# A change to a kernel

A Trainium2 kernel in raw Bass. Each change is traced through the code before it is run; then its result is given, and at the end why.

## The inputs

From the reference program:

~~~python
D_MODEL = 1024
BATCH = 1
SEQ = 1024
DEPTH = 1
HEAD_DIM = 64
GRID_W = 64
N_MEM = 256
NA_HEADS = 6
NA_WIN_ROWS = 8
NA_WIN_COLS = 16
ML_HEADS = 4
ML_CHUNK = 64
GDN_HEADS = 6
GDN_CHUNK = 64
CONV_K = 5
N_DIR = 2
XA_HEADS = 4
XA_HEAD_DIM = D_MODEL // XA_HEADS
D_FF = 4 * D_MODEL
NA_WIDTH = NA_HEADS * HEAD_DIM
ML_WIDTH = ML_HEADS * HEAD_DIM
GDN_WIDTH = GDN_HEADS * HEAD_DIM
D_MIX = NA_WIDTH + ML_WIDTH + GDN_WIDTH
EPS = 1e-6
IN_SIZES = (NA_WIDTH, NA_WIDTH, NA_WIDTH,
            ML_WIDTH, ML_WIDTH, ML_WIDTH, ML_WIDTH, N_DIR * ML_HEADS, N_DIR * ML_HEADS,
            GDN_WIDTH, GDN_WIDTH, GDN_WIDTH, GDN_WIDTH, N_DIR * GDN_HEADS, N_DIR * GDN_HEADS)
IN_OFFSETS = tuple(int(o) for o in np.cumsum(IN_SIZES)[:-1])
P_IN = int(sum(IN_SIZES))
CHUNK = 64
Q_BLOCK = 128
PLE_DIM = 256
FOX_HEADS = 8
FOX_HEAD_DIM = 64
FOX_WIDTH = FOX_HEADS * FOX_HEAD_DIM
RWKV_HEADS = 8
RWKV_HEAD_DIM = 64
RWKV_WIDTH = RWKV_HEADS * RWKV_HEAD_DIM
DECAY_LORA = 64
def setup_inputs(seed=0):
    out = dict(first_inputs(seed))
    for name, value in second_inputs(seed + 1).items():
        if name != "x":
            out[name + "_2"] = value
    return out
def setup_inputs(seed=0):
    import zlib
    import numpy as np
    out = dict(_drawn_inputs(seed))
    spreads = {}
    factors = {'na_rel_bias': 6.281,
     'ml_i_bias': 5.462,
     'norm_xa_w': 4.864,
     'norm_mem_w': 3.556,
     'k_k_2': 2.744,
     'gn_g_2': 4.445,
     'gn_b_2': 23.249,
     'g_ple_2': 200.0,
     'g_ffn_2': 3.393,
     'conv_b_2': 3.298,
     'p_2': 8.0,
     'w_ple_gate_2': 8.0,
     'w_ple_up_2': 8.0}
    for name, (base, spread) in spreads.items():
        noise = np.random.default_rng([zlib.crc32(name.encode()), seed]).standard_normal(out[name].shape)
        drawn = base * np.exp(spread * noise) if base else spread * noise
        out[name] = jnp.asarray(drawn.astype(out[name].dtype))
    for name, factor in factors.items():
        out[name] = (out[name] * factor).astype(out[name].dtype)
    return out
~~~

## The kernel

This version passes the check below. Parts that the changes do not touch are left out, as marked.

~~~python
import math
from contextlib import ExitStack
import numpy as np
import concourse.bass as bass
from concourse import mybir
F32 = mybir.dt.float32
F32R = mybir.dt.float32r
ALU = mybir.AluOpType
ACT = mybir.ActivationFunctionType
AX = mybir.AxisListType
T = 1024
LEVELS = [2, 4, 8, 16, 32]
# ... lines 13 to 16 left out
    out, at, col = [], {}, 0
# ... lines 18 to 21 left out
        at[name] = (col, a.shape[1])
# ... lines 23 to 56 left out
    at, col = {}, 0
    for n, w in PARAM_NAMES + [("gq", 1), ("gk", 1), ("gates", 5), ("gdn_a", 12), ("gdn_dt", 12)]:
        at[n] = col
        col += w
    return at, col
def weight_order():
# ... lines 63 to 68 left out
    for c0, n in ((1408, 256), (1408, 256), (1152, 256), (1664, 256), (0, 384), (384, 384), (1920, 256)):
        yield from cols("w_in", c0, n)
# ... lines 71 to 76 stand in the diff
    yield from cols("w_ff1", 0, 4096)
    for g in range(16):
# ... lines 79 to 85 left out
    for g in range(12):
        if g < 11:
            yield from cols("w_up_2", 256 * g, 256)
            yield from cols("w_up_2", 2816 + 256 * g, 256)
        if g:
# ... lines 91 to 97 stand in the diff
    def up(self):
        self.n += 1
        return self.sem, self.step
    def at(self, i):
        return self.sem, (self.base + i + 1) * self.step
    def last(self):
        return self.sem, self.n * self.step
# ... lines 105 to 109 left out
        at = self.spot.get(ring, 0)
        self.spot[ring] = at + 1
        b = ring[at % len(ring)]
        assert key not in self.of, key
# ... lines 114 to 126 left out
    def filled(self, key):
        b, n = self.of[key]
        return self.full[b], n + 1
    def empty(self, key):
        return self.free[self.of[key][0]], 1
    def emptied(self, key):
        b, n = self.of[key]
        return self.free[b], n + 1
class Tile:
    def __init__(self, key, j, nk, b, m, half, f, hf, a, first, last):
        self.key, self.seg, self.j, self.nk, self.b, self.m = key, key[0], j, nk, b, m
        self.half, self.f, self.hf, self.a, self.first, self.last = half, f, hf, a, first, last
# ... lines 139 to 143 left out
        self.seg, self.js, n = seg, js, len(js)
        self.order = [(w, m - (w == "22")) for m in range(n + 1) for w in self.TURN]
        self.order = [(w, m) for w, m in self.order if 0 <= m < n]
        self.at = {x: i for i, x in enumerate(self.order)}
# ... lines 148 to 182 left out
def program(nc, D, out, S):
    cat = constants()[1]
    pat, pn = param_columns()
    pe, ve, ac, po, sp = nc.tensor, nc.vector, nc.scalar, nc.gpsimd, nc.sync
    with ExitStack() as ctx:
# ... lines 188 to 196 left out
        def dma_sig(name):
            return sig(name, 16)
        def stage_over(first):
            for s in sigs[first:]:
                over[s.step].append((s.n, s.sem))
# ... lines 202 to 209 left out
        RR = place("root", 2760, 1024)
        WR = [place(f"wraw{i}", 4152 + 2048 * i, 2048) for i in range(2)]
        WH = [place(f"whi{i}", 8248 + 2048 * i, 2048, F32R) for i in range(2)]
        WL = [place(f"wlo{i}", 12344 + 2048 * i, 2048, F32R) for i in range(2)]
# ... lines 214 to 224 left out
        X0, H0, Y0, F0 = 0, 8192, 16384, 24576
        def R(off, n, p0=0, p1=128):
            if off < H0:
                return XR[p0:p1, off:off + n]
            return BF[p0:p1, off - H0:off - H0 + n]
        def hp(k, n=8):
            return HH[:, k * T:(k + 1) * T], HH[:, (n + k) * T:(n + k + 1) * T]
        def gp(g, k):
            o = (g % 2) * 4 * T
            return GG[:, o + k * T:o + (k + 1) * T], GG[:, o + (2 + k) * T:o + (3 + k) * T]
# ... lines 235 to 242 left out
        def xk(k):
            return XR[:, k * T:(k + 1) * T]
# ... lines 245 to 251 left out
        bk = Banks(PS, [sem(f"bank_filled{b}") for b in range(8)], [sem(f"bank_emptied{b}") for b in range(8)])
# ... lines 253 to 255 left out
        vo, ao, go = sig("vector_own_step"), sig("scalar_own_step"), sig("pool_own_step")
# ... lines 257 to 262 left out
        lhi, llo = sig("part_high"), sig("part_low")
# ... lines 264 to 268 left out
        def meet():
            for s in sigs:
                if s.step == 16 and s.covered < s.n:
                    sp.wait_ge(*s.last())
# ... lines 273 to 283 left out
        wend, raw_read = {}, {}
# ... lines 285 to 287 left out
        def wtile(name, r0, nk, c0, n):
            j = w_at[0]
            assert order[j] == (name, r0, nk, c0, n), (order[j], name, r0, nk, c0, n)
            w_at[0] += 1
            return j
# ... lines 293 to 296 left out
        def wview(t, j):
            nk, n = order[j][2], order[j][4]
            return t[j % 2][:, 0:nk * n].rearrange("p (k c) -> p k c", k=nk)
        def sp_load(e, upto):
            while loaded[0] < min(upto, len(order)):
                j = loaded[0]
                loaded[0] += 1
                name, r0, nk, c0, n = order[j]
                if j >= 2:
                    e.wait_ge(*(raw_read[j - 2] if j - 2 in by_blocks else (s_wlo, nth(j - 2))))
                parts = ((c0[0], 0, 32), (c0[1], 32, n - 32)) if isinstance(c0, tuple) else ((c0, 0, n),)
                for c, to, m in parts:
                    src = D[name][r0:r0 + 128 * nk, c:c + m].rearrange("(k p) c -> p k c", p=128)
                    e.dma_start(wview(WR, j)[:, :, to:to + m], src).then_inc(s_wld[j % 2], 16)
                landed[j % 2] += 16 * len(parts)
        def ac_cut(e, upto):
            while cut_a[0] < min(upto, len(order)):
                j = cut_a[0]
                cut_a[0] += 1
                if j in by_blocks:
                    continue
                m = order[j][2] * order[j][4]
                e.wait_ge(*w_landed(j))
                if j >= 2:
                    e.wait_ge(*wend[j - 2])
                e.activation(WH[j % 2][:, 0:m], WR[j % 2][:, 0:m], ACT.Copy).then_inc(s_whi, 1)
        def ve_cut(e, upto):
            while cut_v[0] < min(upto, len(order)):
                j = cut_v[0]
                cut_v[0] += 1
                if j in by_blocks:
                    continue
                m = order[j][2] * order[j][4]
                e.wait_ge(s_whi, nth(j))
                e.tensor_tensor(WL[j % 2][:, 0:m], WR[j % 2][:, 0:m], WH[j % 2][:, 0:m].bitcast(F32),
                                ALU.subtract).then_inc(s_wlo, 1)
        def fm(seg, name, c0, cols, nk=8, r0=0, tok=T, wmax=256, mcols=None):
            half, tiles = min(512, tok), []
            for a in range(0, cols, wmax):
                n = min(wmax, cols - a)
                j = wtile(name, r0, nk, c0 + a, n)
                bs = range(0, mcols or n, 128)
                for b in bs:
                    for hf in range(tok // half):
                        f = (a + b) // 128
                        tiles.append(Tile((seg, f, hf), j, nk, b, min(128, n - b), half, f, hf, a,
                                          b == 0 and hf == 0, b == bs[-1] and hf == tok // half - 1))
            return tiles
# ... lines 345 to 352 left out
        def pe_fm(e, t, x, ready=None, ring=None, side=None, at=()):
            ps = bk.take(t.key, ring or RING)
            wh, wl = wview(WH, t.j), wview(WL, t.j)
            sl, c = slice(t.hf * t.half, (t.hf + 1) * t.half), slice(t.b, t.b + t.m)
            o = ps[0:t.m, 0:t.half]
            if t.first:
                e.wait_ge(s_wlo, nth(t.j))
            e.wait_ge(*bk.room(t.key))
            for k in range(t.nk):
                if ready:
                    e.wait_ge(*ready(k))
                xh, xl = x(k)
                e.matmul(o, wh[:, k, c], xh[:, sl], start=(k == 0), stop=False)
                e.matmul(o, wl[:, k, c], xh[:, sl], start=False, stop=False)
                m = e.matmul(o, wh[:, k, c], xl[:, sl], start=False, stop=(k == t.nk - 1))
                if k == t.nk - 1:
                    m.then_inc(*bk.fill(t.key))
                if k in at:
                    next(side)
            if t.last:
                wend[t.j] = bk.filled(t.key)
# ... lines 374 to 434 left out
        def ve_block_low(e, q, i):
            w, n = q.order[i]
            hi, lo = slot_of(q, w)
# ... lines 438 to 530 left out
        def parts_ready(q, hf):
            return lambda k: z_lo.at(piece(q, PIECES[q].index((k, hf) if (k, hf) in PIECES[q] else (k, None))))
        def span(hf):
            return slice(0, T) if hf is None else slice(512 * hf, 512 * hf + 512)
# ... lines 535 to 543 left out
        def pe_last(e, q, tiles, x, feats=range(8)):
# ... lines 545 to 561 left out
        def pe_first_steps(e, tiles, x, ready, feats=None, side=None, at=None, ring=None):
# ... lines 563 to 663 left out
        def a1():
# ... lines 665 to 667 left out
            raw = [AF[:, 4 * T + 1028 * j:4 * T + 1028 * (j + 1)] for j in range(3)]
# ... lines 669 to 685 left out
            late = fm("na_q", "w_in", 0, 384) + fm("na_k", "w_in", 384, 384) + fm("ml_o", "w_in", 1920, 256)
            js = [wtile("w_in", 512 * b, 4, 768, 384) for b in range(2)]
# ... lines 688 to 790 left out
            def ac_gates(e):
                yield from rest(3)
                for hf in range(2):
                    n = no["gates", 0, hf]
                    e.wait_ge(*s_o[n % 4].at(n // 4))
                for j, r in enumerate((rI, rF)):
                    e.dma_start(r, S["ml_if"][j].rearrange("d h t -> h d t")).then_inc(*ml_in.up())
                yield from rest(2)
                e.wait_ge(*ml_in.at(1))
                for s in cout:
                    e.wait_ge(*s.last())
                e.activation(rS, rF, ACT.Abs).then_inc(*ao.up())
                yield
                e.wait_ge(*ao.last())
                e.activation(rS, rS, ACT.Exp, scale=-1.0).then_inc(*ao.up())
                yield
                e.wait_ge(*ao.last())
                e.activation(rS, rS, ACT.Ln, bias=ONE[0:4, :]).then_inc(*ml_log.up())
                yield from rest(10)
                e.wait_ge(*ml_exps.at(0))
                e.activation(R(colT + 320, 192), R(colT + 320, 192), ACT.Exp).then_inc(*ao.up())
                e.activation(smC, smC, ACT.Exp, scale=-1.0).then_inc(*ml_coef.up())
                yield
            def ve_gates(e):
# ... lines 815 to 854 left out
            def pe_gates(e):
                yield from rest(14)
                ps = bk.take("ml_cols", MLR)
                e.wait_ge(*ml_rows.at(0))
                e.wait_ge(*bk.room("ml_cols"))
                for q, rr in enumerate((rI, rM, rS)):
                    for d in range(2):
                        for c in range(8):
                            o = ((q * 2 + d) * 8 + c) * 4
                            m = e.transpose(ps[:, o:o + 4], rr[:, d, c * 128:(c + 1) * 128], C("ident", 0, 4)[:, 0:4])
                m.then_inc(*bk.fill("ml_cols"))
                pv = bk.take("ml_ends", MLR)[:, 0:64].rearrange("p (d h c) -> p d h c", d=2, h=4)
                e.wait_ge(*bk.room("ml_ends"))
                for d in range(2):
                    for h in range(4):
                        m = e.matmul(pv[:, d, h, :], C("ident", 0, 4)[:, h:h + 1].to_broadcast([4, 128]),
                                     rM[:, d, (0 if d else 127):T:128], start=True, stop=True)
                m.then_inc(*bk.fill("ml_ends"))
                yield
            def at(base, q, g, c):
                return R(base + q * T + c * 128, 128, 64 * g, 64 * g + 64)
# ... lines 876 to 1092 left out
            def pe_a1(e):
# ... lines 1094 to 1114 left out
                together(tiles(early + late), beside())
            def ve_a1(e):
# ... lines 1117 to 1121 left out
                ve_cut(e, 1)
                for k in range(8):
                    e.wait_ge(*lhi.at(k))
                    e.tensor_tensor(mp(k)[1], mk(k), mp(k)[0].bitcast(F32), ALU.subtract).then_inc(*llo.up())
# ... lines 1126 to 1132 left out
                for t in conved:
                    if t.first:
                        ve_cut(e, t.j + 2)
                    if t.hf == 1:
                        a, x, g = acc[t.f % 2], raw[t.f % 3], sgb[t.f % 2]
# ... lines 1138 to 1146 left out
                        e.tensor_tensor(g, a, g, ALU.mult).then_inc(*csil.up())
                def tiles(part):
# ... lines 1149 to 1154 stand in the diff
                    yield from ve_heads(e)
                together(tiles(early + late), beside())
            def ac_a1(e):
                e.dma_start(AF[:, 7 * T:9 * T].rearrange("p (k t) -> p k t", k=8),
                            D["memT"].rearrange("(k p) t -> p k t", p=128)).then_inc(*s_mem.up())
                e.dma_start(CB[:, :], D["consts"]).then_inc(*s_const.up())
                e.dma_start(PB[:, :], D["params"]).then_inc(*s_const.up())
                xt = D["xT"].rearrange("(k p) t -> p k t", p=128)
# ... lines 1163 to 1169 left out
                ac_cut(e, 1)
                for k in range(8):
                    e.wait_ge(*rn.at(k))
                    e.activation(mp(k)[0], mk(k), ACT.Copy).then_inc(*lhi.up())
                for n, t in enumerate(memory):
                    ac_evacuate(e, t)
                    if n < 4:
                        e.wait_ge(*s_xin[n].at(0))
                        for q in range(4 * n, 4 * n + 4):
                            ac_square(e, q, sqb[q % 4], xk(q // 2)[:, (q % 2) * 512:(q % 2 + 1) * 512], 7, 4)
                    elif n == 4:
                        ac_root(e, "rms", rstd, 512, 2)
                    elif n < 13:
                        ac_high_of(e, n - 5, bufs, 8)
                for t in conved:
                    if t.first:
                        ac_cut(e, t.j + 2)
                    x, g = raw[t.f % 3], sgb[t.f % 2]
# ... lines 1188 to 1192 left out
                    e.activation(x[:, 2 + 512 * t.hf:514 + 512 * t.hf], bk[t.key], ACT.Copy).then_inc(*bk.empty(t.key))
                    if t.hf == 1:
# ... lines 1195 to 1197 left out
                        e.activation(g, acc[t.f % 2], ACT.Sigmoid).then_inc(*csig.up())
                        e.wait_ge(*csil.at(t.f))
                        e.dma_start(S["gd_qkv"][t.f * 128:(t.f + 1) * 128, :], g).then_inc(*cout[t.f % 2].up())
                def tiles(part):
# ... lines 1202 to 1207 stand in the diff
                    yield from ac_heads(e)
                together(tiles(early + late), beside())
# ... lines 1210 to 1219 left out
            def sp_a1(e):
                sp_load(e, late[-1].j + 3)
            pe_a1(pe), ve_a1(ve), ac_a1(ac), po_a1(po), sp_a1(sp)
# ... lines 1223 to 1235 left out
        nab = dict(q=Y0, k=Y0 + T, v=Y0 + 2 * T, vs=Y0 + 3 * T, BI=Y0 + 4 * T, PX=Y0 + 4 * T + 960, TB=Y0 + 4 * T + 1984,
                   YO=Y0 + 4 * T + 3008)
# ... lines 1238 to 1335 left out
        def ac_na(e, stats):
            PX, TB = nab["PX"], nab["TB"]
            for p in range(3):
                for _ in range(NA_REST + 1):
                    yield
                for r in range(18):
# ... lines 1342 to 1348 left out
                    if r < 16:
                        e.wait_ge(*na_rec.at(u))
                        e.activation(lg, lg, ACT.Copy, scale=sm[:, 2:3]).then_inc(*na_prob.up())
                    if 1 <= r < 17:
# ... lines 1353 to 1356 left out
                        e.activation(R(TB + (r - 1) % 2 * 512, 512), bk[key], ACT.Copy).then_inc(*bk.empty(key))
# ... lines 1358 to 1360 left out
        def sp_na(e, late):
            qT, kT, vT, vS, PX, YO = (nab[n] for n in ("q", "k", "v", "vs", "PX", "YO"))
            rel = D["rel"].tensor
            for p in range(3):
# ... lines 1365 to 1376 left out
                for h in range(2):
                    e.wait_ge(*bk.emptied(("na_y", p, h)))
                    e.dma_start(S["y"][p * 128:(p + 1) * 128, h * 512:(h + 1) * 512], R(YO, 512)).then_inc(*na_out.up())
                    if p == 2 and h == 0:
                        late(e)
        def gdn():
# ... lines 1383 to 1387 left out
            EGJ = g96[7].rearrange("p (k g q) -> p k g q", k=16, g=2)
            ESJ = g96[10].rearrange("p (k d q) -> p k d q", k=16, d=2)
# ... lines 1390 to 1395 stand in the diff
                for j in range(3):
                    e.dma_start(R(QKV + 3 * j * T, 3 * T).rearrange("p (k t) -> p k t", k=3),
                                S["gd_qkv"][384 * j:384 * (j + 1), :].rearrange("(k p) t -> p k t", p=128)).then_inc(*gd_in[j].up())
            def pe_unit_row(e, f):
                for hf in range(2):
                    ps = bk.take(("gd_un", f, hf), ALL)
                    e.wait_ge(*un_squared[f % 2].at(f // 2))
                    e.wait_ge(*bk.room(("gd_un", f, hf)))
# ... lines 1404 to 1415 stand in the diff
                e.wait_ge(*bk.room("gd_sums"))
                for d in range(2):
# ... lines 1418 to 1421 left out
                m.then_inc(*bk.fill("gd_cum"))
                for j in range(3):
# ... lines 1424 to 1439 stand in the diff
                e.scalar_tensor_tensor(g3[GG], g3[GG], -1.0, g96[GC][:, 0:12].unsqueeze(1).to_broadcast([128, 8, 12]),
                                       ALU.mult, ALU.mult).then_inc(*gd_decay.up())
                for f in (1, 3, 5):
# ... lines 1443 to 1454 stand in the diff
                    e.tensor_tensor(src, src, un_rt[f], ALU.mult).then_inc(*un_done.up())
# ... lines 1456 to 1469 left out
            def ac_gates(e):
                e.wait_ge(*bk.emptied("gd_gates"))
                e.activation(g96[BE], g96[BE], ACT.Sigmoid).then_inc(*ao.up())
# ... lines 1473 to 1479 left out
                for f in (0, 2, 4):
                    e.wait_ge(*gd_in[f // 3].at(0))
# ... lines 1482 to 1491 left out
                e.wait_ge(*bk.emptied("gd_sums"))
# ... lines 1493 to 1499 stand in the diff
                    ps = bk.take(("gd_turn", n), RING)
                    e.wait_ge(*(un_done.at(5) if f0 == 3 else gd_in[2].at(0)))
# ... lines 1502 to 1510 left out
            def ac_turn(e):
                for n, (i, dst, f0) in enumerate(turns):
                    if n % 2:
                        e.wait_ge(*bk.filled(("gd_turn", n)))
                        e.activation(R(dst + i * 384, 384), bk["gd_turn", n][:, 0:384], ACT.Copy).then_inc(*bk.empty(("gd_turn", n)))
            pe_turn(pe), ve_turn(ve), ac_turn(ac)
# ... lines 1517 to 1523 left out
            ve.memset(R(ST, 384), 0.0).then_inc(*vo.up())
# ... lines 1525 to 1631 left out
                m.then_inc(*bk.fill(("gd_w", n)))
                yield
# ... lines 1634 to 1639 stand in the diff
                yield
                yield
# ... lines 1642 to 1674 left out
                    yield
                yield
# ... lines 1677 to 1682 stand in the diff
                if s >= 2:
                    e.wait_ge(*bk.filled(("gd_o", 2 * s - 3)))
# ... lines 1685 to 1695 left out
                for c in range(2):
                    h = (64 * c, 64 * c + 64)
                    e.activation(R(Us[s % 2][1 - c if d else c], 384, *h), bk[key][h[0]:h[1], 0:384],
                                 ACT.Copy).then_inc(*(bk.empty(key) if c else ao.up()))
                e.wait_ge(*bk.filled(("gd_w", n)))
                e.activation(halves(R(wks[d][s % 2], 384)), bk.pair(("gd_w", n))[:, :, 0:192], ACT.Copy).then_inc(*bk.empty(("gd_w", n)))
# ... lines 1702 to 1833 left out
            def late(e):
# ... lines 1835 to 1878 left out
        hn_sq, hn_sum, hn_root, hn_done = sig("heads_squared"), sig("heads_summed"), sig("heads_root"), sig("heads_normed")
        z_in, y_in = dma_sig("gd_z_in"), dma_sig("y_in")
# ... lines 1881 to 1886 stand in the diff
        gd_kbv, gd_faded, gd_sub, gd_twice = sig("gd_keys_values"), sig("gd_faded"), sig("gd_u_less"), sig("gd_second_pass")
        gdn()
# ... lines 1889 to 1892 left out
        def a2():
# ... lines 1894 to 1896 left out
            outs = abreast_last(fm("out", "w_out", 0, 1024))
            FEATS, LAST = (3, 4, 0, 1, 2, 5, 6, 7), (5, 6, 7, 0, 1, 2, 3, 4)
            def yp(k):
                return hp((k + 3) % 8)
# ... lines 1901 to 1904 left out
            def ac_y_high(e, n):
                e.activation(yp(FEATS[n])[0], y_row(FEATS[n]), ACT.Copy).then_inc(*lhi.up())
            def ve_y_low(e, n):
                k = FEATS[n]
                e.wait_ge(*lhi.at(n))
                e.tensor_tensor(yp(k)[1], y_row(k), yp(k)[0].bitcast(F32), ALU.subtract).then_inc(*llo.up())
            def sp_rows(e):
                for k in range(3):
                    e.dma_start(y_row(k), S["y"][k * 128:(k + 1) * 128, :]).then_inc(*lp[k].up())
                def x_of(j, k0, n):
                    e.dma_start(XR[:, k0 * T:(k0 + n) * T].rearrange("p (k t) -> p k t", k=n),
                                D["xT"][k0 * 128:(k0 + n) * 128, :].rearrange("(k p) t -> p k t", p=128)).then_inc(*x_rows[j].up())
# ... lines 1917 to 1919 left out
                e.dma_start(KM.rearrange("p (k t) -> p k t", k=8),
                            S["xk"].rearrange("(k p) t -> p k t", p=128)).then_inc(*kv_in.up())
                e.dma_start(VM.rearrange("p (k t) -> p k t", k=2),
                            S["xv"].rearrange("(k p) t -> p k t", p=128)).then_inc(*kv_in.up())
                e.wait_ge(*llo.at(7))
# ... lines 1925 to 1945 left out
            def ac_out(e):
                ac_heads_squared(e)
                for n in range(3):
                    if n == 2:
                        e.wait_ge(*lp[0].at(0))
                    ac_y_high(e, n)
                ac_heads_root(e)
                for n in (3, 4):
                    e.wait_ge(*lp[FEATS[n]].at(0))
                    ac_y_high(e, n)
                e.wait_ge(*bk.filled(("gd", 2, 1)))
                for n in (5, 6, 7):
                    for hf in range(2):
                        e.wait_ge(*bk.emptied(("gd", n - 5, hf)))
                    ac_y_high(e, n)
                ac_square_and_cut(e, 0, outs, "out", xa_gain, sqb, lambda e, t: t.first and ac_cut(e, t.j + 2))
                for f in (6, 7):
                    ac_square_of(e, 0, f, "out", sqb)
# ... lines 1964 to 1966 left out
            pT = [AF[:, (8 + j) * T:(9 + j) * T] for j in range(2)]
# ... lines 1968 to 1979 left out
            def raw(k):
                return R(H0 + (8 + k) * T, T)
# ... lines 1982 to 2034 left out
            def ve_xa(e, r):
# ... lines 2036 to 2055 left out
                if 0 <= u < UNITS:
# ... lines 2057 to 2059 left out
                    e.tensor_copy(pT[u % 2][:, 512:1024], bk["xa_t", u, 1]).then_inc(*bk.empty(("xa_t", u, 1)))
                u = r - 3
                if 0 <= u < UNITS:
# ... lines 2063 to 2066 left out
                    else:
                        for dv in range(2):
                            hi, lo = (x[:, span(u % 2)] for x in hp(6 + dv))
                            e.wait_ge(*xo_high((u, dv)))
                            e.tensor_tensor(lo, bk["xa_o", u, dv], hi.bitcast(F32), ALU.subtract).then_inc(*bk.empty(("xa_o", u, dv)))
# ... lines 2072 to 2077 left out
                if r >= 8:
                    for k in (2 * r - 16, 2 * r - 15):
                        e.wait_ge(*xo_high(k))
                        e.tensor_tensor(hp(k)[1], raw(k), hp(k)[0].bitcast(F32), ALU.subtract).then_inc(*llo.up())
            def ac_xa(e, r):
# ... lines 2083 to 2098 left out
                if 0 <= u < UNITS:
# ... lines 2100 to 2102 left out
                    e.activation(pT[u % 2][:, 0:512], bk["xa_t", u, 0], ACT.Copy).then_inc(*bk.empty(("xa_t", u, 0)))
                u = r - 3
                if 0 <= u < UNITS:
                    h, hf = divmod(u, 2)
                    if u < 6:
                        e.wait_ge(*bk.filled(("xa_o", u, 1)))
                        e.wait_ge(*xo_out[1].at(u - 1))
                        e.activation(xob[1], bk["xa_o", u, 1], ACT.Copy).then_inc(*bk.empty(("xa_o", u, 1)))
# ... lines 2111 to 2166 left out
        def a3():
# ... lines 2168 to 2172 left out
            q = Seven("ff", [wtile("w_ff1", 0, 8, 256 * g, 256) for g in range(2, 16)])
            down = [fm(("down", g), "w_ff2", 0, 1024, nk=2, r0=256 * g, wmax=1024) for g in range(16)]
# ... lines 2175 to 2191 left out
            def raw(g, k):
                if g == 0:
                    return XR[:, (5 + k) * T:(6 + k) * T]
                r = (g - 1) % 4
                return R(H0 + (8 * (r // 2) + 4 + 2 * (r % 2) + k) * T, T)
# ... lines 2197 to 2223 left out
            def ve_t_low(e, w, k):
                hi, lo = xblock(q, w, k)
                e.wait_ge(*t_hi.at(t_cut(w, k)))
                e.tensor_tensor(lo, fp[w](k), hi.bitcast(F32), ALU.subtract).then_inc(*t_lo.up())
            def ve_low(e, g):
                for k in range(2):
                    hi, lo = gp(g, k)
# ... lines 2231 to 2330 left out
            def ac_out(e, i):
                w, n = q.order[i]
                key = q.key(w, n)
                if w == "11":
                    e.wait_ge(*q.done[w, n])
                    if n >= 2:
                        e.wait_ge(*sv_st["21"].at(n - 2))
                    e.activation(p1[n % 2], bk[key], ACT.Copy).then_inc(*sv_p1.up())
                elif w == "S1":
                    e.wait_ge(*q.done[w, n])
                    if n:
                        e.wait_ge(*sv_st["22"].at(n - 1))
                    e.activation(p5, bk[key], ACT.Copy).then_inc(*sv_p5.up())
                if i:
                    ac_square(e, i - 1)
# ... lines 2346 to 2496 left out
        def a4(pe_fox, ve_fox, ac_fox, po_fox, sp_fox, load_first):
# ... lines 2498 to 2557 left out
            def ve_a4(e):
# ... lines 2559 to 2584 left out
                for t in shift:
                    raw = raws[t.f % 3]
# ... lines 2587 to 2718 left out
        def b2():
# ... lines 2720 to 3017 left out
            def raw(k):
                return R(H0 + (8 + k) * T, T)
# ... lines 3020 to 3397 left out
            def ac_in(e, i):
                yield
                yield
                e.wait_ge(*bk.filled(("rw_g", i)))
                e.activation(R(G1, 512), bk["rw_g", i], ACT.Copy).then_inc(*bk.empty(("rw_g", i)))
                yield
                e.wait_ge(*bk.filled(("rw_kv", i)))
                if i >= 2:
                    e.wait_ge(*bk.filled(("rw_ot", i - 2)))
                e.activation(qg(R(Os[i % 2], 512)), gq(bk["rw_kv", i]), ACT.Copy).then_inc(*bk.empty(("rw_kv", i)))
                yield from rest(11)
                if i >= 2:
                    e.wait_ge(*bk.filled(("rw_o", i - 2, 1)))
                e.wait_ge(*bk.filled(("rw_u", i)))
                e.activation(R(us[i % 2], 512), bk["rw_u", i], ACT.Copy).then_inc(*bk.empty(("rw_u", i)))
                e.wait_ge(*bk.filled(("rw_w", i)))
                e.activation(R(wTs[i % 2], 512).rearrange("p (c e) -> p c e", c=2), bk.pair(("rw_w", i))[:, :, 0:256],
                             ACT.Copy).then_inc(*bk.empty(("rw_w", i)))
                yield
# ... lines 3417 to 3421 left out
            def sp_in(e, i):
                yield from rest(15)
# ... lines 3424 to 3588 left out
            sp.dma_start(R(WG, 512), D["w_gate_up_2"]).then_inc(*rw_wg.up())
            loop(lambda i: sp_pre(sp, i), lambda i: sp_in(sp, i), lambda i: sp_scan(sp, i), fox[4])
            return o_tiles
        def out_tiles():
            tiles = []
            for f in range(0, 8, 2):
                js = [wtile(n, 0, 4, f * 128, 256) for n in ("w_o_fox_2", "w_o_rwkv_2")]
# ... lines 3596 to 3607 left out
        def a5():
# ... lines 3609 to 3622 left out
            def ve_a5(e):
                for k in range(4):
                    e.wait_ge(*lhi.at(k))
                    e.tensor_tensor(hp(4 + k)[1], raw(4 + k), hp(4 + k)[0].bitcast(F32), ALU.subtract).then_inc(*llo.up())
# ... lines 3627 to 3636 left out
                for k in range(8):
                    e.wait_ge(*lhi.at(4 + k))
                    e.tensor_tensor(hp(k)[1], xk(k), hp(k)[0].bitcast(F32), ALU.subtract).then_inc(*llo.up())
# ... lines 3640 to 3648 left out
            def ac_a5(e):
                for k in range(4):
                    e.wait_ge(*lp[k].at(0))
                    e.activation(hp(4 + k)[0], raw(4 + k), ACT.Copy).then_inc(*lhi.up())
                    if k == 1:
                        ac_cut(e, tiles[0].j + 2)
                for n, t in enumerate(tiles):
# ... lines 3656 to 3658 left out
                    e.activation(gbs[n % 6], gbs[n % 6], ACT.Sigmoid).then_inc(*g_act.up())
                e.wait_ge(*bk.filled(tiles[-1].key))
                for k in range(8):
                    e.wait_ge(*merged.at(2 * k + 1))
                    e.activation(hp(k)[0], xk(k), ACT.Copy).then_inc(*lhi.up())
                e.wait_ge(*llo.at(11))
                e.dma_start(xv, S["x_spill"].rearrange("(k p) t -> p k t", p=128)).then_inc(*x_back.up())
                ac_square_and_cut(e, 3, outs, "out2", ffn2_gain, sqb, lambda e, t: ac_cut(e, t.j + 2))
            def raw(k):
                return R(H0 + (8 + k) * T, T)
            def sp_a5(e):
                for k in range(4):
                    e.dma_start(raw(4 + k), S["y2"][(4 + k) * 128:(5 + k) * 128, :]).then_inc(*lp[k].up())
# ... lines 3672 to 3685 left out
        def a6():
# ... lines 3687 to 3692 left out
            up, down = [], []
            for g in range(12):
                if g < 11:
                    js = [wtile("w_up_2", 0, 8, 2816 * s + 256 * g, 256) for s in range(2)]
# ... lines 3697 to 3717 left out
            def ve_a6(e):
# ... lines 3719 to 3722 left out
                for part, g in turns():
# ... lines 3724 to 3731 left out
                    for n, t in enumerate(up[g]):
                        i, j = 8 * g + n, 22 * t.a + 2 * g + t.f
                        u = 4 * g + 2 * t.f + t.hf
                        raw, acc, hal = raws[i % 3], accs[t.a][u % 2], halo[:, 2 * t.a:2 * t.a + 2]
                        e.wait_ge(*bk.filled(t.key))
                        e.tensor_tensor(raw[:, 2:514], bk[t.key], RR[:, span(t.hf)], ALU.mult).then_inc(*bk.empty(t.key))
                        e.wait_ge(*bk.emptied(t.key))
                        if t.hf == 0:
                            e.memset(raw[:, 0:2], 0.0).then_inc(*vo.up())
                            e.tensor_copy(hal, raw[:, 512:514]).then_inc(*vo.up())
                        else:
                            e.tensor_copy(raw[:, 0:2], hal).then_inc(*vo.up())
# ... lines 3744 to 3746 left out
                        e.scalar_tensor_tensor(acc, raw[:, 1:513], PC("conv_w_2", 44 + j), acc, ALU.mult, ALU.add).then_inc(*vo.up())
                        e.wait_ge(*vo.last())
                        e.scalar_tensor_tensor(acc, raw[:, 0:512], PC("conv_w_2", j), acc, ALU.mult, ALU.add).then_inc(*cv_done.up())
                        if t.a == 0:
                            if t.last:
                                ve_cut(e, up[g][2].j + 2)
# ... lines 3753 to 3758 left out
                        hi, lo = (x[:, t.hf * 512:(t.hf + 1) * 512] for x in gp(g, t.f))
                        e.tensor_tensor(lo, a, hi.bitcast(F32), ALU.subtract).then_inc(*cv_lo.up())
                ve_low_piece(e, 4, 7, ple_gain)
            def ac_a6(e):
                ac_cut(e, up[0][2].j + 1)
                for f in (6, 7):
                    ac_square_of(e, 3, f, "out2", out2_sqb)
                ac_root_of(e, 3, "ffn2_rms", RR, EPS, z_r)
                for part, g in turns():
                    if part is down:
                        ac_cut(e, down[g][0].j + 2)
# ... lines 3770 to 3772 left out
                    ac_cut(e, up[g][2].j + 1)
                    for n, t in enumerate(up[g]):
                        i, u = 8 * g + n, 4 * g + 2 * t.f + t.hf
                        a = accs[0][u % 2]
                        if t.a == 0:
                            if t.last:
                                ac_cut(e, up[g][2].j + 2)
# ... lines 3780 to 3783 left out
                        if g >= 2 and n == 2:
                            e.wait_ge(*bk.filled(down[g - 2][-1].key))
# ... lines 3786 to 3863 stand in the diff
            if s.step == 16 and s.covered < s.n:
                sp.wait_ge(*s.last())
        for i in range(2):
            sp.wait_ge(s_wld[i], landed[i])
SCRATCH = [("na_q", [384, T]), ("na_k", [384, T]), ("na_v", [T, 384]), ("ml_q", [256, T]), ("ml_k", [256, T]),
           ("ml_kt", [T, 256]), ("ml_v", [T, 256]), ("ml_o", [256, T]), ("ml_if", [2, 2, 4, T]),
           ("gd_qkv", [1152, T]), ("gd_z", [384, T]), ("gd_g", [24, T]), ("xk", [1024, 256]), ("xv", [256, 1024]),
           ("y", [1024, T]), ("xo", [1024, T]), ("x_spill", [1024, T]), ("fox_qk", [1024, T]), ("fox_v", [T, 512]),
           ("fox_f", [8, T]), ("fox_c", [8, T]), ("zr", [1792, T]), ("rw_d", [1024, T]), ("gates", [2048, T]), ("y2", [1024, T])]
DIRECT = ["w_in", "w_out", "w_xq", "w_xkv", "w_xo", "w_ff1", "w_ff2", "w_in_2", "w_decay_up_2", "w_aaa_up_2",
          "w_gate_up_2", "w_o_fox_2", "w_o_rwkv_2", "w_out_2", "w_up_2", "w_down_2", "w_ple_gate_2", "w_ple_up_2"]
def layout(z):
# ... lines 3876 to 3882 left out
    d["pT"] = turned(z["p_2"][0, 0])
    d["rel"] = np.pad(z["na_rel_bias"][0], ((0, 0), (0, 0), (48, 48)))
    at, n = param_columns()
# ... lines 3886 to 3888 left out
    for name, key in (("gq", "g_qnorm_2"), ("gk", "g_knorm_2")):
# ... lines 3890 to 3912 left out
~~~

## The check

Each version is built for the chip and then run in the instruction-level simulator with its race detector on. The run must end, and the outputs must be finite and agree with the reference within bounds. A version can fail by a data race, a semaphore race, a deadlock, NaN or inf, wrong values, a read of memory that it has not written, or a refusal by the build. The simulator fills memory that was never written with NaN and refuses most reads of bytes that still belong to an earlier tile.

## Change 1, to the kernel above

~~~diff
--- before.py
+++ after.py
@@ -71,6 +71,8 @@
     yield "w_in", 0, 4, 768, 384
     yield "w_in", 512, 4, 768, 384
     yield from cols("w_in", 3344, 384)
+    yield "pT", 0, 2, 0, 1024
+    yield "w_ple_up_2", 0, 2, 0, 1024
     yield from cols("w_out", 0, 1024)
     yield from cols("w_xq", 0, 1024)
     yield from cols("w_xo", 0, 1024)
@@ -91,7 +93,6 @@
             yield from cols("w_down_2", 0, 1024, r0=256 * (g - 1), nk=2, w=1024)
     for f in range(0, 8, 2):
         yield "w_ple_gate_2", 0, 8, f * 128, 256
-        yield "w_ple_up_2", 0, 2, f * 128, 256
 class Sig:
     def __init__(self, sem, step):
         self.sem, self.step, self.n, self.base, self.covered = sem, step, 0, 0, 0
@@ -1149,6 +1150,7 @@
                     for t in part:
                         ve_evacuate(e, t)
                         yield
+                    ve_cut(e, late[-1].j + 3)
                 def beside():
                     yield from gates_steps(ve_gates(e))
                     yield from units(e, ve_unit)
@@ -1202,6 +1204,7 @@
                     for t in part:
                         ac_evacuate(e, t)
                         yield
+                    ac_cut(e, late[-1].j + 3)
                 def beside():
                     yield from gates_steps(ac_gates(e))
                     yield from units(e, ac_unit)
@@ -1390,6 +1393,29 @@
             un_sq = [R(X0 + (1 + f) * T, T) for f in range(6)]
             un_rt = [R(H0 + f * T, T) for f in range(6)]
             ALL = tuple(range(8))
+            pj, wj = wtile("pT", 0, 2, 0, 1024), wtile("w_ple_up_2", 0, 2, 0, 1024)
+            ple = [Tile(("ple", f, hf), wj, 2, 128 * f, 128, 512, f, hf, 0, f + hf == 0, f + hf == 8)
+                   for f in range(8) for hf in range(2)]
+            def ple_stage(t):
+                return R(Y0 + t.f * T + 512 * t.hf, 512)
+            def pe_ple(e, some_of):
+                for t in some_of:
+                    pe_fm(e, t, lambda k: (wview(WH, pj)[:, k], wview(WL, pj)[:, k]), None, ALL)
+                    if t.last:
+                        wend[pj] = wend[wj]
+            def ve_ple(e, some_of):
+                for t in some_of:
+                    e.wait_ge(*bk.filled(t.key))
+                    e.tensor_copy(ple_stage(t), bk[t.key]).then_inc(*bk.empty(t.key))
+            def sp_ple(e):
+                sp_load(e, wj + 3)
+                for g in gd_in:
+                    e.wait_ge(*g.at(0))
+                for t in ple:
+                    if t.hf:
+                        for hf in range(2):
+                            e.wait_ge(*bk.emptied(("ple", t.f, hf)))
+                        e.dma_start(S["gd_qkv"][t.f * 128:(t.f + 1) * 128, :], R(Y0 + t.f * T, T)).then_inc(*ple_out.up())
             def ac_in(e):
                 e.dma_start(R(X0, T, 0, 24), S["gd_g"]).then_inc(*gd_gin.up())
             def sp_in(e):
@@ -1404,12 +1430,14 @@
                     e.matmul(ps, C("blk"), un_sq[f][:, hf * 512:(hf + 1) * 512], start=True,
                              stop=True).then_inc(*bk.fill(("gd_un", f, hf)))
             def pe_gates(e):
+                pe_ple(e, ple[0:6])
                 ps = bk.take("gd_gates", RING)
                 e.wait_ge(*gd_gin.at(0))
                 e.wait_ge(*bk.room("gd_gates"))
                 for i in range(8):
                     m = e.transpose(ps[:, i * 24:(i + 1) * 24], R(X0 + i * 128, 128, 0, 24), C("ident", 0, 24)[:, 0:24])
                 m.then_inc(*bk.fill("gd_gates"))
+                pe_ple(e, ple[6:9])
                 pA, pB = bk.take("gd_cum", RING), bk.take("gd_sums", RING)
                 e.wait_ge(*gd_decay.at(0))
                 e.wait_ge(*bk.room("gd_cum"))
@@ -1424,16 +1452,20 @@
                     of = C(("h0", "h1")[j]).to_broadcast([128, 128]) if j < 2 else C("blk")
                     m = e.matmul(pB[:, 96 * j:96 * j + 96], of, g96[GG], start=True, stop=True)
                 m.then_inc(*bk.fill("gd_sums"))
+                pe_ple(e, ple[9:12])
                 for f in range(6):
                     pe_unit_row(e, f)
+                pe_ple(e, ple[12:16])
             def ve_gates(e):
                 gv = bk["gd_gates"][:, 0:192].rearrange("p (i c) -> p i c", c=24)
+                ve_ple(e, ple[0:6])
                 e.wait_ge(*bk.filled("gd_gates"))
                 e.tensor_copy(g3[GG], gv[:, :, 12:24]).then_inc(*vo.up())
                 e.tensor_copy(g3[BE], gv[:, :, 0:12]).then_inc(*bk.empty("gd_gates"))
                 e.wait_ge(*vo.last())
                 e.tensor_tensor(g3[GG], g3[GG], PB[:, pat["gdn_dt"]:pat["gdn_dt"] + 12].unsqueeze(1).to_broadcast([128, 8, 12]),
                                 ALU.add).then_inc(*gd_pre.up())
+                ve_ple(e, ple[6:9])
                 e.wait_ge(*gd_log.at(0))
                 e.scalar_tensor_tensor(g96[GG], g96[GG], 0.0, g96[TM1], ALU.max, ALU.add).then_inc(*vo.up())
                 e.wait_ge(*vo.last())
@@ -1443,12 +1475,14 @@
                     q = R(QKV + f * T, T)
                     e.wait_ge(*gd_in[f // 3].at(0))
                     e.tensor_tensor(un_sq[f], q, q, ALU.mult).then_inc(*un_squared[1].up())
+                ve_ple(e, ple[9:12])
                 e.wait_ge(*bk.filled("gd_cum"))
                 e.tensor_copy(g96[GC], bk["gd_cum"][:, 0:96]).then_inc(*bk.empty("gd_cum"))
                 e.wait_ge(*bk.emptied("gd_cum"))
                 e.wait_ge(*bk.filled("gd_sums"))
                 e.tensor_tensor(g96[KSF], bk["gd_sums"][:, 192:288], g96[GC], ALU.subtract).then_inc(*vo.up())
                 e.tensor_copy(R(G0 + 96 * EGL, 192), bk["gd_sums"][:, 0:192]).then_inc(*bk.empty("gd_sums"))
+                ve_ple(e, ple[12:16])
                 for f in range(6):
                     src = R(QKV + f * T, T)
                     e.wait_ge(*un_root.at(f))
@@ -1493,7 +1527,7 @@
                 e.activation(g96[KSF], g96[KSF], ACT.Exp).then_inc(*gd_exps.up())
                 e.activation(g96[EGC], g96[GC], ACT.Exp).then_inc(*gd_exps.up())
                 e.activation(R(G0 + 96 * EGL, 192), R(G0 + 96 * EGL, 192), ACT.Exp).then_inc(*gd_exps.up())
-            sp_in(sp), ac_in(ac), pe_gates(pe), ve_gates(ve), ac_gates(ac)
+            sp_in(sp), ac_in(ac), pe_gates(pe), ve_gates(ve), ac_gates(ac), sp_ple(sp)
             turns = [(i, dst, f0) for dst, f0 in ((vTM, 6), (kTM, 3)) for i in range(8)]
             def pe_turn(e):
                 for n, (i, dst, f0) in enumerate(turns):
@@ -1634,6 +1668,8 @@
             def ve_prep(e, n):
                 d, s, i = unit(n)
                 M, Ym, Xa, Xt = (R(x[d], 384) for x in (D1s, Yms, Xas, Xts))
+                if n == 8:
+                    ve_cut(e, wj + 2)
                 e.wait_ge(*bk.filled(("gd_d", n)))
                 e.tensor_tensor(gq(Yms[d]), bk["gd_d", n][:, 0:384].rearrange("p (g q d) -> p g q d", g=2, q=3),
                                 by_head(GC, d, i), ALU.subtract).then_inc(*bk.empty(("gd_d", n)))
@@ -1677,6 +1713,8 @@
             def ac_prep(e, n):
                 d, s, i = unit(n)
                 Ym, D1, D2 = R(Yms[d], 384), R(D1s[d], 384), R(ats[d][s % 2], 384)
+                if n == 8:
+                    ac_cut(e, wj + 2)
                 e.wait_ge(*bk.emptied(("gd_d", n)))
                 if n >= 2:
                     e.wait_ge(*bk.emptied(("gd_x", n - 2, 4)))
@@ -1881,6 +1919,7 @@
         mixers = len(sigs)
         na_q, na_k, na_v, na_rel, na_out = (dma_sig(f"na_{n}") for n in ("q_in", "k_in", "v_in", "rel_in", "out"))
         na_av, na_exp, na_rec, na_prob = (sig(f"na_{n}") for n in ("av", "exp", "recip", "prob"))
+        ple_out = dma_sig("ple_out")
         gd_gin, gd_in, gd_pre, gd_log, gd_decay, gd_exps = dma_sig("gd_gates_in"), [dma_sig(f"gd_in{j}") for j in range(3)], sig("gd_pre"), sig("gd_log"), sig("gd_decay"), sig("gd_exps")
         un_squared, un_root, un_done = [sig(f"unit_squared{j}") for j in range(2)], sig("unit_root"), sig("unit_done")
         gd_x0, gd_xa0, gd_mask, gd_dec = ([sig(f"gd_{n}{d}") for d in range(2)] for n in ("x0_", "xa0_", "mask", "decay"))
@@ -3786,78 +3825,63 @@
                         e.activation(gp(g, t.f)[0][:, t.hf * 512:(t.hf + 1) * 512], a, ACT.Copy).then_inc(*cv_hi.up())
             def sp_a6(e):
                 sp_load(e, down[-1][-1].j + 3)
-                e.wait_ge(*bk.filled(down[9][-1].key))
-                for k in range(2):
-                    e.dma_start(AF[:, (6 + k) * T:(7 + k) * T], D["pT"][k * 128:(k + 1) * 128, :]).then_inc(*p_in.up())
+                for g, f in ((9, 0), (10, 4)):
+                    e.wait_ge(*bk.filled(down[g][-1].key))
+                    e.dma_start(AF[:, (4 - f) * T:(8 - f) * T].rearrange("p (f t) -> p f t", f=4),
+                                S["gd_qkv"][f * 128:(f + 4) * 128, :].rearrange("(f p) t -> p f t", p=128)).then_inc(*ple_in.up())
             pe_a6(pe), ve_a6(ve), ac_a6(ac), sp_a6(sp)
-        p_in = dma_sig("p_in")
+        ple_in = dma_sig("ple_in")
         a6()
         count_anew()
         ple_done, x_out, ple_open = sig("ple_added"), dma_sig("x_out"), sig("ple_gate_open")
         def a7():
             sqb = [AF2[:, j * T:(j + 1) * T] for j in range(2)]
             sgs = [AF2[:, 512 * j:512 * (j + 1)] for j in range(4)]
-            tiles = []
-            def pp(k):
-                return gp(1, k)
-            def raw(k):
-                return AF[:, (6 + k) * T:(7 + k) * T]
-            for f in range(0, 8, 2):
-                js = [wtile("w_ple_gate_2", 0, 8, f * 128, 256), wtile("w_ple_up_2", 0, 2, f * 128, 256)]
-                for s, j in enumerate(js):
-                    for ff in range(2):
-                        for hf in range(2):
-                            tiles.append(Tile(("ple", s, f + ff, hf), j, (8, 2)[s], ff * 128, 128, 512, f + ff, hf, s,
-                                              ff + hf == 0, ff + hf == 2))
+            tiles = fm("ple", "w_ple_gate_2", 0, 1024)
+            def ple(t):
+                return AF[:, (4 + t.f) % 8 * T + t.hf * 512:(4 + t.f) % 8 * T + (t.hf + 1) * 512]
             def pe_a7(e):
                 for n, t in enumerate(tiles):
-                    if n == 4:
-                        e.wait_ge(*llo.at(1))
-                    pe_fm(e, t, pp if t.a else hp, parts_ready(4, None) if n == 0 else None)
+                    pe_fm(e, t, hp, parts_ready(4, None) if n == 0 else None)
                     if n == 1:
                         pe_sums(e, 4, "ple_rms")
+            def ve_gated(e, n, t):
+                sg, o = sgs[n % 4], xk(t.f)[:, t.hf * 512:(t.hf + 1) * 512]
+                e.wait_ge(*ple_open.at(n))
+                e.wait_ge(*ple_in.at(t.f // 4))
+                e.tensor_tensor(sg, sg, ple(t), ALU.mult).then_inc(*vo.up())
+                e.wait_ge(*vo.last())
+                e.tensor_tensor(o, o, sg, ALU.add).then_inc(*ple_done.up())
             def ve_a7(e):
                 ve_cut(e, tiles[0].j + 2)
                 for f in range(1, 8):
                     ve_add_square(e, 4, f, sqb)
-                for k in range(2):
-                    hi, lo = pp(k)
-                    e.wait_ge(*lhi.at(k))
-                    e.tensor_tensor(lo, raw(k), hi.bitcast(F32), ALU.subtract).then_inc(*llo.up())
                 e.wait_ge(*z_r.at(4))
                 for n, t in enumerate(tiles):
                     if t.first:
                         ve_cut(e, t.j + 2)
-                    sg, o = sgs[2 * (t.f % 2) + t.hf], xk(t.f)[:, t.hf * 512:(t.hf + 1) * 512]
-                    if t.a == 0:
-                        e.wait_ge(*bk.filled(t.key))
-                        if t.f >= 2:
-                            e.wait_ge(*ple_done.at(2 * t.f + t.hf - 4))
-                        e.tensor_tensor(sg, bk[t.key], RR[:, span(t.hf)], ALU.mult).then_inc(*bk.empty(t.key))
-                    else:
-                        e.wait_ge(*ple_open.at(2 * t.f + t.hf))
-                        e.wait_ge(*bk.filled(t.key))
-                        e.tensor_tensor(sg, sg, bk[t.key], ALU.mult).then_inc(*bk.empty(t.key))
-                        e.wait_ge(*bk.emptied(t.key))
-                        e.tensor_tensor(o, o, sg, ALU.add).then_inc(*ple_done.up())
+                    e.wait_ge(*bk.filled(t.key))
+                    e.tensor_tensor(sgs[n % 4], bk[t.key], RR[:, span(t.hf)], ALU.mult).then_inc(*bk.empty(t.key))
+                    if n:
+                        ve_gated(e, n - 1, tiles[n - 1])
+                ve_gated(e, n, t)
+            def ac_out(e, n):
+                e.wait_ge(*ple_done.at(2 * n + 1))
+                e.dma_start(out[n * 128:(n + 1) * 128, :], xk(n)).then_inc(*x_out.up())
             def ac_a7(e):
                 ac_cut(e, tiles[0].j + 2)
                 for f in range(8):
                     ac_square_of(e, 4, f, ("down2", 10), sqb)
-                for k in range(2):
-                    e.wait_ge(*p_in.last())
-                    e.activation(pp(k)[0], raw(k), ACT.Copy).then_inc(*lhi.up())
                 ac_root_of(e, 4, "ple_rms", RR, EPS, z_r)
                 for n, t in enumerate(tiles):
                     if t.first:
                         ac_cut(e, t.j + 2)
-                    if t.a == 0:
-                        sg = sgs[2 * (t.f % 2) + t.hf]
-                        e.wait_ge(*bk.emptied(t.key))
-                        e.activation(sg, sg, ACT.Sigmoid).then_inc(*ple_open.up())
-                    elif t.hf:
-                        e.wait_ge(*ple_done.at(2 * t.f + t.hf))
-                        e.dma_start(out[t.f * 128:(t.f + 1) * 128, :], xk(t.f)).then_inc(*x_out.up())
+                    sg = sgs[n % 4]
+                    e.wait_ge(*bk.emptied(t.key))
+                    e.activation(sg, sg, ACT.Sigmoid).then_inc(*ple_open.up())
+                    if t.f and t.hf == 0:
+                        ac_out(e, t.f - 1)
+                ac_out(e, 7)
             pe_a7(pe), ve_a7(ve), ac_a7(ac), sp_load(sp, len(order))
         a7()
         for s in sigs:
~~~

### Trace

1. The hunks, in order.
- `weight_order` gains `"pT", 0, 2, 0, 1024` and `"w_ple_up_2", 0, 2, 0, 1024` before `w_out`. The four small `w_ple_up_2` tiles at the end go.
- The `tiles` generators in `ve_a1` and `ac_a1` end with a cut up to `late[-1].j + 3`.
- `gdn` gains `pj`, `wj`, sixteen `ple` tiles, the stage at `Y0`, `pe_ple`, `ve_ple` and `sp_ple`. These touch WH/WL, the PSUM ring `ALL`, `S["gd_qkv"]` and `ple_out`.
- Calls to `pe_ple` and `ve_ple` are put among the gate steps, and `sp_ple(sp)` is called.
- `ve_prep` and `ac_prep` cut up to `wj + 2` at `n == 8`.
- `ple_out` is a new DMA signal.
- `sp_a6` loads the stored product into AF, and `p_in` becomes `ple_in`.
- `a7` takes tiles from `fm("ple", "w_ple_gate_2", 0, 1024)` and multiplies by the AF data instead of a PSUM product.

2. Does the weight order still match? Let L be `late[-1].j`. If the tiles at column 3344 end `late` (the lines that add them are left out), then `pj` = L+1 and `wj` = L+2. `sp_load(e, late[-1].j + 3)` loads indices through L+2, which is `wj`. Each tile is 2*1024 = 2048 columns, the exact width of WR, WH and WL. `pT` has 256 rows and 1024 columns, so the source slice fits, and `D["pT"]` was already a DMA source. In `a7`, `fm` takes four tiles of 256 columns with nk 8. `order` now has exactly `"w_ple_gate_2", 0, 8, f * 128, 256` for f = 0, 2, 4, 6. The order agrees.

3. Can the early cuts hang? `ac_cut` for L+1 waits on `wend[L-1]`, and for L+2 on `wend[L]`. Both are set by `pe_a1`, which is emitted first. The SP load of L+1 waits for the low cut of L-1, and that of L+2 for the cut of L. These run forward. `wend[pj] = wend[wj]` is set after the last product, so the later cut of `wj + 1`, which overwrites the buffer of `pj`, has its wait. `sp_load(e, wj + 3)` overwrites WR only after the low cuts.

4. Are the product operands right? For f = 0 the slice is columns 0:128 of the 1024-column stationary view. For f = 7 it is 896:1024. The moving slice is 0:512 or 512:1024. `first` holds only for (0, 0); `last` needs f+hf = 8, which is only (7, 1). The output is 512 fp32 values, one bank. `pe_fm` waits for the low cut of `wj`. Low cuts are issued in order of j, so the cut of `pj` is covered too. Numerically, the same three-part product as before is formed.

5. Is the DRAM reuse ordered? `sp_ple` waits for all three `gd_in` loads before storing to rows 0 to 1023 of the 1152-row `gd_qkv`. Each store waits for both halves to be emptied. Whether the stage at `Y0`, reused by the `nab` q, k and v loads, is covered by a wait on `ple_out` depends on lines left out. `meet` waits on every uncovered step-16 signal, but its calls there are not printed.

6. Could the new PSUM order deadlock? PE fills `gd_cum` and `gd_sums`, then runs `ple[9:12]`. VectorE drains `ple[9:12]` before it drains `gd_cum`. If ring `ALL` is fresh, entries 9, 10 and 11 take banks 1, 2 and 3. Should `gd_cum` sit in one of them, PE would wait at `bk.room` for a drain that VectorE places later. `RING` and its position are left out. If `RING` equals `ALL`, one counter serves both and the near banks differ. This stays a possibility, not a finding.

7. In `a7`, is the small buffer safe? At n = 0, `sgs[0]` is written, and AC applies the sigmoid after `bk.emptied`. At n = 1, `sgs[1]` is written, then `ve_gated` for 0 waits for `ple_open.at(0)`. At n = 4, `sgs[0]` is rewritten; its last reader, the add in `ve_gated(0)`, is covered by the wait on `vo.last()` in `ve_gated(1)`, whose multiply comes after that add on VectorE. The final call uses n = 15. f = 0 reads AF at 4T, which matches the load at 4T:8T. f = 4 reads AF at 0, which matches the second load. `ac_out(7)` waits for `ple_done.at(15)`. The data path is sound.

8. Which names do the PSUM takes use? In `gdn`, `Tile(("ple", f, hf), ...)` gives keys ("ple", 0, 0) through ("ple", 7, 1), and `pe_fm` calls `bk.take(t.key, ...)` on each. In `a7`, `fm` builds `Tile((seg, f, hf), ...)` with seg "ple" and f = (a + b) // 128. Its first tile is ("ple", 0, 0) again, and all sixteen repeat. The old `a7` keys had four parts, `("ple", s, f + ff, hf)`, and met nothing.

9. Does anything let a key be taken twice? `take` says `assert key not in self.of, key`. The one `Banks` object is made once. The body of `count_anew` is left out. Yet right after `count_anew()`, `a7` calls `ac_square_of(e, 4, f, ("down2", 10), sqb)`, whose segment name belongs to tiles taken in `a6`. Such a lookup would fail if the table had been emptied. `Sig.base` explains what that call renews: indices of signals. Some segments also carry separate names across the two blocks, as "out" and "out2". The printed evidence is that `of` persists, so the first `pe_fm` in `a7` meets the assertion while the program is built.

10. Weighing. The repeated bank key would stop the build on every schedule, before any simulated deadlock from step 6 or race from step 5. The reservation is a left-out line that could clear `of`. Forecast: the build refuses this version at the assertion in `take` on ("ple", 0, 0).

Verdict before the run: the build refuses it (chance of passing: 27 in 100).

### Result

The version deadlocked.

~~~text
DeadlockException: Deadlock detected!
simulate(): machine quiescent with 8 timeline(s) still parked — deadlock:
  Core 0: DVE is stuck at I-40106 (TensorTensor, kernel.py:3852): gd_in0 (Sem201) is 320 and must be >= 336. Everything found on this core that adds to it has run; SP I-39658 (DMACopy, kernel.py:3830) is the last in program order.
  Core 0: PE is stuck at I-39876 (EventSemaphore, just before kernel.py:366): weights_low_part (Sem119) is 128 and must be >= 129. DVE I-40124 (TensorTensor, kernel.py:332) would add 1, but comes 10 instructions after I-40106, where DVE is stuck; 1 more instruction would add to it.
  Core 0: ACT is stuck at I-40260 (Activation, kernel.py:3881): bank_emptied4 (Sem112) is 283 and must be >= 284. DVE I-40110 (TensorTensor, kernel.py:3864) would add 1, but comes 2 instructions after I-40106, where DVE is stuck; 2 more instructions would add to it.
  Core 0: SP is stuck at I-40326 (EventSemaphore): gd_in1 (Sem202) is 208 and must be >= 336. ACT I-40262 (DMACopy, kernel.py:3870) would add 16, but comes 1 instruction after I-40260, where ACT is stuck; 7 more instructions would add to it.
~~~

## Trying a fix

Line 3852 is the multiply in `ve_gated`; its wait is on `ple_in`, which reuses the semaphore named `gd_in0`. The last adder, SP at line 3830, is the `ple_in` load in `sp_a6`. 320 is 20 counts of 16, and both loads have run. They were counts 19 and 20. `count_anew()` stands between `a6()` and `a7`, and likely sets `base` to `n`, since `at(0)` in `a7` asks for (20 + 0 + 1) * 16 = 336, a third load that nobody issues. VectorE then never cuts the next weights nor empties more banks, so PE, ACT and SP stop. The line set off is `e.wait_ge(*ple_in.at(t.f // 4))`; the old code used `p_in.last()`. The wait must name loads issued before the renewal. `last()` counts from `n` and does so without depending on `base`. No other printed new wait in `a7` crosses the renewal this way.

~~~diff
--- before.py
+++ after.py
@@ -3849,5 +3849,5 @@
                 sg, o = sgs[n % 4], xk(t.f)[:, t.hf * 512:(t.hf + 1) * 512]
                 e.wait_ge(*ple_open.at(n))
-                e.wait_ge(*ple_in.at(t.f // 4))
+                e.wait_ge(*ple_in.last())
                 e.tensor_tensor(sg, sg, ple(t), ALU.mult).then_inc(*vo.up())
                 e.wait_ge(*vo.last())
~~~

`ple_in.last()` asks for 20 * 16 = 320, the value already reached, and it covers both halves of the stored product. Neither load waits on anything in `a7`, so no cycle arises. The rest of `a7` was never run to its end: reuse of the four `sgs` buffers, the outputs and the final waits could still hide a race. Values of the early product are unchecked so far as well. These seem sound from the printed lines. Chance of passing: 86 in 100.

The patched version passed the check.

The run confirms the count: with `last()` the program ends and its outputs agree in the simulator, though the patched version was not run on a chip. The fault is cured, with more order than needed. Multiplies for `t.f` below 4 now also wait for the second load, so the overlap that `t.f // 4` sought is given up. The run also bears out that `a7` held no second fault for the check to find.

## Why change 1 failed

The code of `Sig` decides the case: `at(i)` adds `self.base`, while `last()` returns `self.n * self.step` and does not read `base`. The body of `count_anew` is left out, but the awaited 336 for `at(0)` means that `base` was 20 at this wait, the number of counts already made. Before the change, `e.wait_ge(*p_in.last())` in `ac_a7` guarded the reads of the `pT` loads across the same `count_anew()`. A chip would hang too: the Trainium skill's page on debugging hangs lists unsatisfiable semaphore waits as a cause.

The trace in hindsight. Step 7 called the data path sound after checking AF addresses and `ple_open`, but never evaluated `e.wait_ge(*ple_in.at(t.f // 4))`. Step 9 even said that `count_anew()` renews "indices of signals". Joined with `(self.base + i + 1) * self.step`, that suggests that index 0 lies beyond both loads, so the data path was not sound. The removed `e.wait_ge(*p_in.last())` showed the form that crosses the recount.

Step 8 was right that the sixteen keys repeat, and the patched version keeps the same `("ple", f, hf)` keys in both places. The conclusion of step 9, that the first `pe_fm` in `a7` meets the assertion, was false, and so was the forecast that step 10 built on it: the build finished and the run reached `a7`. Seeing `("down2", 10)` named in `a7` did not prove that the table of keys persists.

The hang feared in step 6 did not occur. The patched version keeps those products on the ring `ALL` and ran to its end. It also keeps the reuse of the stage raised in step 5, and the check reported no race there.

To carry over. When a change moves a wait across a call that resets a signal's base, or rewrites a wait that already crosses one, work out the awaited value on the far side and compare it with all increments ever issued; here `at(i)` counts from the base and `last()` does not.
